# Re-wrapping of long lines and small rewrites of the index helpers across the trunk kernel (SBUF ring table, weight loads, low-half subtraction, slot lookup, channel constants, routing one-hots)

A Trainium2 kernel in raw Bass, reviewed for correctness before it was run.

## The reference

~~~python
import jax, jax.numpy as jnp
from jax import lax
import numpy as np
D_MODEL = 1024
BATCH = 1
SEQ = 1024
DEPTH = 1
N_META = 16
HEAD_DIM = 64
CONF_HEADS = 8
SC_HEADS = 8
CONF_W = CONF_HEADS * HEAD_DIM
SC_W = SC_HEADS * HEAD_DIM
MIX_W = CONF_W + SC_W
PROJ_W = 2 * CONF_W + 3 * SC_W
CONF_KERNEL = 31
SC_KERNEL = 3
N_GROUPS = 4
EXPERTS_PER_GROUP = 8
N_EXPERTS = N_GROUPS * EXPERTS_PER_GROUP
TOP_K_EXPERT = 2
D_EXPERT = 512
MOE_BLOCK = 256
EPS = 1e-6
kernel_name = "hymba_conformer_shortconv_hier_moe"
def rms_norm(x, g):
    xf = x.astype(jnp.float32)
    y = xf * lax.rsqrt(jnp.mean(xf * xf, axis=-1, keepdims=True) + EPS)
    return (y * g.astype(jnp.float32)).astype(x.dtype)
def layer_norm(x, g, b):
    xf = x.astype(jnp.float32)
    mu = jnp.mean(xf, axis=-1, keepdims=True)
    xc = xf - mu
    y = xc * lax.rsqrt(jnp.mean(xc * xc, axis=-1, keepdims=True) + EPS)
    return (y * g.astype(jnp.float32) + b.astype(jnp.float32)).astype(x.dtype)
def causal_depthwise_conv(x, w):
    k, c = w.shape
    return lax.conv_general_dilated(
        x, w[:, None, :].astype(x.dtype), window_strides=(1,), padding=[(k - 1, 0)],
        dimension_numbers=("NWC", "WIO", "NWC"), feature_group_count=c)
def hierarchical_route(xf, w_rg, b_rg, w_re, b_re):
    x32 = xf.astype(jnp.float32)
    g_logits = x32 @ w_rg.astype(jnp.float32) + b_rg.astype(jnp.float32)
    g_prob = jax.nn.softmax(g_logits, axis=-1)
    g_top, g_idx = lax.top_k(g_prob, 1)
    e_logits = (x32 @ w_re.astype(jnp.float32) + b_re.astype(jnp.float32)).reshape(
        -1, N_GROUPS, EXPERTS_PER_GROUP)
    e_logits = jnp.take_along_axis(e_logits, g_idx[:, :, None], axis=1)[:, 0]
    e_prob = jax.nn.softmax(e_logits, axis=-1)
    e_top, e_loc = lax.top_k(e_prob, TOP_K_EXPERT)
    e_top = e_top / jnp.sum(e_top, axis=-1, keepdims=True)
    expert_id = g_idx * EXPERTS_PER_GROUP + e_loc
    expert_w = g_top * e_top
    return expert_id.astype(jnp.int32), expert_w
def routed_experts(xf, expert_id, expert_w, w_gate, w_up, w_down):
    n_tok, d = xf.shape
    n_asg = n_tok * TOP_K_EXPERT
    n_blocks = -(-n_asg // MOE_BLOCK) + N_EXPERTS
    flat_e = expert_id.reshape(-1)
    order = jnp.argsort(flat_e)
    sorted_e = flat_e[order]
    counts = jnp.bincount(flat_e, length=N_EXPERTS)
    padded = (counts + MOE_BLOCK - 1) // MOE_BLOCK * MOE_BLOCK
    pad_end = jnp.cumsum(padded)
    pad_start = pad_end - padded
    start = jnp.cumsum(counts) - counts
    dest_sorted = pad_start[sorted_e] + jnp.arange(n_asg, dtype=jnp.int32) - start[sorted_e]
    dest = jnp.zeros((n_asg,), jnp.int32).at[order].set(dest_sorted.astype(jnp.int32))
    src_tok = jnp.arange(n_asg, dtype=jnp.int32) // TOP_K_EXPERT
    row_tok = jnp.full((n_blocks * MOE_BLOCK,), n_tok, jnp.int32).at[dest].set(src_tok)
    block_e = jnp.minimum(
        jnp.searchsorted(pad_end, jnp.arange(n_blocks, dtype=jnp.int32) * MOE_BLOCK, side="right"),
        N_EXPERTS - 1)
    x_pad = jnp.concatenate([xf, jnp.zeros((1, d), xf.dtype)], axis=0)
    x_blocks = x_pad[row_tok].reshape(n_blocks, MOE_BLOCK, d)
    def expert_block(args):
        xb, e = args
        hid = jax.nn.silu(xb @ w_gate[e]) * (xb @ w_up[e])
        return hid @ w_down[e]
    y_blocks = lax.map(expert_block, (x_blocks, block_e))
    y_asg = y_blocks.reshape(-1, d)[dest].reshape(n_tok, TOP_K_EXPERT, d)
    return jnp.einsum("nk,nkd->nd", expert_w.astype(y_asg.dtype), y_asg)
def setup_inputs(seed: int = 0) -> dict:
    key = jax.random.key(seed)
    ks = jax.random.split(key, 20)
    f32 = jnp.float32
    nrm = lambda k, shape, scale: jax.random.normal(k, shape, f32) * scale
    return {
        "x": nrm(ks[0], (BATCH, SEQ, D_MODEL), 1.0),
        "meta_tokens": nrm(ks[1], (N_META, D_MODEL), 1.0),
        "norm_mix_g": 1.0 + nrm(ks[2], (DEPTH, D_MODEL), 0.02),
        "w_in": nrm(ks[3], (DEPTH, D_MODEL, PROJ_W), D_MODEL ** -0.5),
        "conf_dw_w": nrm(ks[4], (DEPTH, CONF_KERNEL, CONF_W), CONF_KERNEL ** -0.5),
        "conf_dw_b": nrm(ks[5], (DEPTH, CONF_W), 0.02),
        "conf_ln_g": 1.0 + nrm(ks[6], (DEPTH, CONF_W), 0.02),
        "conf_ln_b": nrm(ks[7], (DEPTH, CONF_W), 0.02),
        "sc_conv_w": nrm(ks[8], (DEPTH, SC_KERNEL, SC_W), SC_KERNEL ** -0.5),
        "w_out": nrm(ks[9], (DEPTH, MIX_W, D_MODEL), MIX_W ** -0.5),
        "norm_ffn_g": 1.0 + nrm(ks[10], (DEPTH, D_MODEL), 0.02),
        "w_router_group": nrm(ks[11], (DEPTH, D_MODEL, N_GROUPS), D_MODEL ** -0.5),
        "b_router_group": nrm(ks[12], (DEPTH, N_GROUPS), 0.01),
        "w_router_expert": nrm(ks[13], (DEPTH, D_MODEL, N_EXPERTS), D_MODEL ** -0.5),
        "b_router_expert": nrm(ks[14], (DEPTH, N_EXPERTS), 0.01),
        "w_exp_gate": nrm(ks[15], (DEPTH, N_EXPERTS, D_MODEL, D_EXPERT), D_MODEL ** -0.5),
        "w_exp_up": nrm(ks[16], (DEPTH, N_EXPERTS, D_MODEL, D_EXPERT), D_MODEL ** -0.5),
        "w_exp_down": nrm(ks[17], (DEPTH, N_EXPERTS, D_EXPERT, D_MODEL), D_EXPERT ** -0.5),
        "final_norm_g": 1.0 + nrm(ks[18], (D_MODEL,), 0.02),
    }
def reference(x, meta_tokens, norm_mix_g, w_in, conf_dw_w, conf_dw_b, conf_ln_g, conf_ln_b,
              sc_conv_w, w_out, norm_ffn_g, w_router_group, b_router_group, w_router_expert,
              b_router_expert, w_exp_gate, w_exp_up, w_exp_down, final_norm_g):
    bsz = x.shape[0]
    meta = jnp.broadcast_to(meta_tokens.astype(x.dtype)[None], (bsz, N_META, D_MODEL))
    h = jnp.concatenate([meta, x], axis=1)
    t_len = h.shape[1]
    for l in range(DEPTH):
        xn = rms_norm(h, norm_mix_g[l])
        proj = xn @ w_in[l]
        u, gl, sc_b, sc_c, v = jnp.split(
            proj, [CONF_W, 2 * CONF_W, 2 * CONF_W + SC_W, 2 * CONF_W + 2 * SC_W], axis=-1)
        a = u * jax.nn.sigmoid(gl)
        a = causal_depthwise_conv(a, conf_dw_w[l]) + conf_dw_b[l]
        a = jax.nn.silu(layer_norm(a, conf_ln_g[l], conf_ln_b[l]))
        s = sc_b * causal_depthwise_conv(sc_c * v, sc_conv_w[l])
        h = h + jnp.concatenate([a, s], axis=-1) @ w_out[l]
        hn = rms_norm(h, norm_ffn_g[l]).reshape(-1, D_MODEL)
        expert_id, expert_w = hierarchical_route(
            hn, w_router_group[l], b_router_group[l], w_router_expert[l], b_router_expert[l])
        moe = routed_experts(hn, expert_id, expert_w, w_exp_gate[l], w_exp_up[l], w_exp_down[l])
        h = h + moe.reshape(bsz, t_len, D_MODEL)
    out = rms_norm(h, final_norm_g)
    return out[:, N_META:]
_drawn_inputs = setup_inputs
def setup_inputs(seed=0):
    import zlib
    import numpy as np
    out = dict(_drawn_inputs(seed))
    spreads = {}
    factors = {'conf_ln_g': 3.148,
     'conf_ln_b': 3.46,
     'norm_ffn_g': 2.668,
     'b_router_group': 5.206,
     'b_router_expert': 5.513,
     'final_norm_g': 2.913}
    for name, (base, spread) in spreads.items():
        noise = np.random.default_rng([zlib.crc32(name.encode()), seed]).standard_normal(out[name].shape)
        drawn = base * np.exp(spread * noise) if base else spread * noise
        out[name] = __import__('jax').numpy.asarray(drawn.astype(out[name].dtype))
    for name, factor in factors.items():
        out[name] = (out[name] * factor).astype(out[name].dtype)
    return out
~~~

## The kernel before

This version passed the check below.

Parts that the change does not touch are left out, as marked.

~~~python
import concourse.bass as bass
from concourse import mybir
from concourse.alu_op_type import AluOpType as ALU
ACT = mybir.ActivationFunctionType
AX = mybir.AxisListType
F32 = mybir.dt.float32
F32R = mybir.dt.float32r
I32 = mybir.dt.int32
U32 = mybir.dt.uint32
P = 128
D = 1024
KD = D // P
META = 16
SEQ = 1024
NT = SEQ // P
TG = META + SEQ
CW = 512
NJ = CW // P
TAPS, STAPS = 31, 3
HELP = 12
PAD = TAPS - 1 - META
ROLES = 5
GL, UU, CC, VV, BB = range(ROLES)
NX = 4
BLK = [(0, 348), (348, 346), (694, 346)]
NCH = TAPS + 3 + STAPS
CB, LG, LB, SW = TAPS, TAPS + 1, TAPS + 2, TAPS + 3
NG, NEG = 4, 8
NE = NG * NEG
NL = NG + NE
F = 512
KF = F // P
GUC, DNC = 8, 4
NC = GUC + DNC
AHEAD = DNC
RING = 6
MAXB = 2 * SEQ // P
MAX_LAST = NE + MAXB - 2
SLOTS = MAX_LAST + 4
EPS = 1e-6
HALF = P // 2
OOB = 4096
class Tally:
    def __init__(self, eng, sem):
        self.eng, self.sem, self.n, self.term = eng, sem, 0, None
    def value(self):
        return self.n if self.term is None else self.term + self.n
    def step(self, ins):
        ins.then_inc(self.sem, 1)
        self.n += 1
        self.eng.wait_ge(self.sem, self.value())
    def loop(self, i, per):
        self.saved, self.per = self.n, per
# ... lines 54 to 58 left out
def trunk(nc, x, meta, w_in, chan, g_mix, w_out, g_ffn, w_rt, b_rt, w_gate, w_up, w_down, g_fin, out):
    hn_rows = nc.dram_tensor("hn_rows", (SEQ, D), F32).ap()
    y_rows = nc.dram_tensor("y_rows", (2 * SEQ, D), F32).ap()
    R1, R2, R3, R4, ST, SM = 0, 66560, 107520, 140288, 157056, 206208
    base0 = (nc.sbuf_base + 31) // 32 * 32
    def at(name, shape, dt, offset):
        return nc.alloc_sbuf_tensor_at(name, shape, dt, offset=base0 + offset)
    class Bump:
# ... lines 67 to 121 left out
    b_sq = r("b_sq", [P, D])
    r = Bump(R2, R3)
    one_r = r("one_r", [P, 2 * NT, P], F32R)
    one_s = r("one_s", [P, 2 * NT, SLOTS])
    val_s = r("val_s", [P, 2 * NT, 3, SLOTS], F32R)
    g_sh = r("g_sh", [P, NT, NG])
    g_ex = r("g_ex", [P, NT, NG])
    g_one = r("g_one", [P, NT, NG])
    g_key = r("g_key", [P, NT, NG])
    sel = r("sel", [P, NT, NEG])
    sel2 = r("sel2", [P, NT, NEG])
    key = r("key", [P, NT, NEG])
    o1 = r("o1", [P, NT, NEG])
    o2 = r("o2", [P, NT, NEG])
    vec = r("vec", [P, 12, NT])
    wk = r("wk", [P, 2, NT])
    wk_hi = r("wk_hi", [P, 2, NT], F32R)
    wk_lo = r("wk_lo", [P, 2, NT], F32R)
    w_inv = r("w_inv", [P, SLOTS])
    id_inv = r("id_inv", [P, SLOTS])
    dd = r("dd", [P, 2, NT])
    dd_i = r("dd_i", [P, 2, NT], I32)
    sl_i = r("sl_i", [P, 2, NT], I32)
    ro_i = r("ro_i", [P, 2, NT], I32)
    sl_f = r("sl_f", [P, 2, NT])
    ro_f = r("ro_f", [P, 2, NT])
    count = r("count", [P, NE])
    nblk = r("nblk", [P, NE])
    s_end = r("s_end", [P, NE])
    s_beg = r("s_beg", [P, NE])
    junk = r("junk", [P, NE])
    tab = r("tab", [P, 1])
    raw = at("raw", [P, ST // 4 + NC * D], F32, R1)
    ring = [at(f"ring{i}", [P, 2, D], F32R, R1 + NC * D * 4 + 8 * D * i if i < 2 else R2 + 8 * D * (i - 2)) for i in range(RING)]
    xt_hi = at("xt_hi", [P, KD, P], F32R, R2 + 8 * D * (RING - 2))
    xt_lo = at("xt_lo", [P, KD, P], F32R, R2 + 8 * D * (RING - 2) + D * 4)
    r = Bump(R4, ST)
    ht_hi = r("ht_hi", [P, KF, P], F32R)
    ht_lo = r("ht_lo", [P, KF, P], F32R)
    x_g = r("x_g", [P, D])
    y_sb = r("y_sb", [P, D])
    hid = r("hid", [P, F])
    sil = r("sil", [P, F])
    r = Bump(R1, R3)
    ys = r("ys", [P, NT, 2, D])
    f_sq = r("f_sq", [P, D])
    g_fin_b = at("g_fin_b", [P, D], F32, R2 + 8 * D * (RING - 2))
    stage = at("stage", [P, NC, D], F32, ST)
    tap_mul = [at(f"tap_mul{i}", [P, SEQ], F32, ST + (1 + i) * D * 4) for i in range(2)]
    tap_sum = at("tap_sum", [P, SEQ], F32, ST + 3 * D * 4)
    r = Bump(SM, SM + 6624)
    ident = r("ident", [P, P])
    ones_cw = r("ones_cw", [P, P])
    chan_sb = r("chan_sb", [P, NJ * NCH])
    logit = r("logit", [P, NT, NL])
    w_rt_sb = r("w_rt_sb", [P, KD, NL])
    b_rt_b = r("b_rt_b", [P, NL])
    stat = r("stat", [P, 3, 32])
    eps = r("eps", [P, 1])
    unread = r("unread", [P, 1])
    gidx = r("gidx", [P, SLOTS], I32)
    sidx = r("sidx", [P, SLOTS], I32)
    wgt = r("wgt", [P, SLOTS])
    gidx_cur = r("gidx_cur", [P, 1], I32)
    sidx_cur = r("sidx_cur", [P, 1], I32)
    slot_expert = r("slot_expert", [1, SLOTS], I32)
    slot_even = r("slot_even", [1, SLOTS], I32)
    slot_big = r("slot_big", [1, SLOTS], I32)
    expert_last = r("expert_last", [1, NE], I32)
    ps = nc.alloc_psum_tensor("ps", [P, 8, 512], F32)
    def sem(name):
        return nc.alloc_semaphore(name)
# ... lines 194 to 272 left out
    EV_A, EV_D = 6, 9
    WO_SLOT = [5, 6, 7, 8, 9, 10, 11, 0]
# ... lines 275 to 277 left out
    def tile_cols(n):
        return (0, META) if n == 0 else (META + (n - 1) * P, P)
    def rows(t):
        return mix[:, :, bass.ds(t * P, P)] if not isinstance(t, int) else mix[:, :, t * P:(t + 1) * P]
    def raw_chunk(even, c):
        if isinstance(even, int):
            o = even * (ST // 4) + c * D
            return raw[:, o:o + D]
        return raw[:, bass.ds(even * (ST // 4) + c * D, D)]
    def half(h):
        return slice(512 * h, 512 * h + 512)
    def quarter(q):
        return slice(256 * q, 256 * q + 256)
    def split8(ap):
        return ap.rearrange("p (k c) -> p k c", c=P)
    block_cm = nc.Block()
    block = block_cm.__enter__()
    @block.sync
    def _(sp):
        sp.wait_ge(meta_zero, 1)
        sp.dma_start(x_in[0:META, 0, :], meta).then_inc(x_full[0], 16)
        sp.dma_start(g_mix_b[:], g_mix.partition_broadcast(P)).then_inc(param_in[0], 16)
        for n in range(1, NX):
            sp.dma_start(x_in[:, n, :], x[(n - 1) * P:n * P, :]).then_inc(x_full[n], 16)
        sp.dma_start(stage[:, GL, :], w_in[GL]).then_inc(wi_full[GL], 16)
        for n in range(NX, NT + 1):
            if n == NT:
                sp.dma_start(stage[:, UU, :], w_in[UU]).then_inc(wi_full[UU], 16)
            sp.wait_ge(scaled, n - NX + 1)
            sp.dma_start(x_in[:, n % NX, :], x[(n - 1) * P:n * P, :]).then_inc(x_full[n % NX], 16)
        sp.dma_start(chan_sb[:], chan).then_inc(param_in[1], 16)
        for q in (CC, VV, BB):
            sp.dma_start(stage[:, q, :], w_in[q]).then_inc(wi_full[q], 16)
        for k in range(KD - 1):
            sp.dma_start(stage[:, WO_SLOT[k], :], w_out[k * P:(k + 1) * P, :]).then_inc(wo_full[k], 16)
        sp.dma_start(w_rt_sb[:], w_rt.rearrange("(k p) n -> p k n", p=P)).then_inc(param_in[2], 16)
        sp.dma_start(b_rt_b[:], b_rt.partition_broadcast(P)).then_inc(param_in[3], 16)
        with sp.Fori(0, NJ - 1) as j:
            for q in range(ROLES):
                sp.wait_ge(wi_l, ROLES * j + q + 1)
                sp.dma_start(stage[:, q, :], w_in[bass.ds(ROLES * j + ROLES + q, 1)].rearrange("a p n -> (a p) n")).then_inc(wi_full[q], 16)
        sp.wait_ge(wi_l, ROLES * NJ)
        sp.dma_start(stage[:, WO_SLOT[7], :], w_out[7 * P:8 * P, :]).then_inc(wo_full[7], 16)
        sp.wait_ge(proj, NJ * ROLES * 3)
        sp.dma_start(g_ffn_b[:], g_ffn.partition_broadcast(P)).then_inc(g2_in, 16)
        for t in range(2):
            sp.dma_start(x_res[:, t, :], x[t * P:(t + 1) * P, :]).then_inc(xr_full[t], 16)
        def load_chunk(e, c, even):
            if c < GUC:
                src, k, q = (w_up if c % 2 else w_gate), KD, c // 2
            else:
                src, k, q = w_down, KF, c - GUC
            if isinstance(e, int):
                ap = src[e].rearrange("(p k) f -> p (k f)", k=k)
            else:
                ap = src[bass.ds(e, 1)].rearrange("a (p k) f -> (a p) (k f)", k=k)
            if not isinstance(e, int) or e:
                sp.wait_ge(st_full[c], e * 16)
            sp.dma_start(raw_chunk(even, c), ap[:, q * D:(q + 1) * D]).then_inc(st_full[c], 16)
        sp.wait_ge(wo_l, KD)
        sp.wait_ge(conv_done, NJ)
        for c in range(NC):
            load_chunk(0, c, 1)
        with sp.Fori(0, 3) as i:
            for par in range(2):
                sp.wait_ge(hn_done, 2 * i + par + 1)
                sp.dma_start(hn_rows[bass.ds((2 * i + par) * P, P), :], hn[:, par, :]).then_inc(hn_out[par], 16)
                sp.dma_start(x_res[:, par, :], x[bass.ds((2 * i + par + 2) * P, P), :]).then_inc(xr_full[par], 16)
        for t in (6, 7):
            sp.wait_ge(hn_done, t + 1)
            sp.dma_start(hn_rows[t * P:(t + 1) * P, :], hn[:, t % 2, :]).then_inc(hn_out[t % 2], 16)
        sp.wait_ge(op_done, NT)
        for c in range(NC):
            load_chunk(1, c, 0)
        sp.wait_ge(tables, 1)
        def last_slot(e):
            return sp.value_load(expert_last[0:1, bass.ds(e, 1)] if not isinstance(e, int) else expert_last[0:1, e:e + 1],
                                 min_val=0, max_val=MAX_LAST)
        def load_gate_up(e, even):
            slot = last_slot(e - 2)
            for c in range(GUC):
                sp.wait_ge(part_l, slot * NC + c + 1)
                load_chunk(e, c, even)
        def load_down(e, even):
            slot = last_slot(e - 2)
            for c in range(GUC, NC):
                sp.wait_ge(part_l, slot * NC + NC + c + 1)
                load_chunk(e, c, even)
        load_gate_up(2, 1)
        with sp.Fori(0, (NE - 4) // 2) as i:
# ... lines 368 to 373 left out
        load_down(NE - 1, 0)
        last = sp.value_load(expert_last[0:1, NE - 1:NE], min_val=NE - 1, max_val=MAX_LAST)
        sp.wait_ge(xt_l, last + 2)
        sp.wait_ge(used, last * NC + GUC - DNC)
        sp.dma_start(g_fin_b[:], g_fin.partition_broadcast(P)).then_inc(g3_in, 16)
        sp.wait_ge(y_out, last * 16 + 16)
        for t in range(NT):
            for k in range(2):
                sp.dma_start(ys[:, t, k, :], y_rows[k * SEQ + t * P:k * SEQ + (t + 1) * P, :]).then_inc(ys_full[t], 16)
        for t in range(NT):
            sp.wait_ge(o_done, t + 1)
            sp.dma_start(out[t * P:(t + 1) * P, :], ys[:, t, 1, :]).then_inc(o_out[t % 2], 16)
        for h in range(2):
            sp.wait_ge(o_out[h], 16 * NT // 2)
    @block.gpsimd
    def _(pool):
        own = Tally(pool, pool_own)
        nc.gpsimd.memset(x_in[:, 0, :], 0.0).then_inc(meta_zero, 1)
        own.step(nc.gpsimd.memset(ident[:], 0.0))
        nc.gpsimd.affine_select(out=ident[:], in_=ident[:], compare_op=ALU.not_equal, fill=1.0, base=0,
                                pattern=[[-1, P]], channel_multiplier=1).then_inc(consts, 1)
        nc.gpsimd.memset(ones_cw[:], 1.0 / CW).then_inc(consts, 1)
        def wi_low(q, count):
            pool.wait_ge(wi_h, count)
            nc.gpsimd.tensor_tensor(wi_lo[:, q, :], stage[:, q, :], wi_hi[:, q, :].bitcast(F32), ALU.subtract).then_inc(wi_l, 1)
        with pool.Fori(0, NJ) as j:
            for q in range(ROLES):
                wi_low(q, ROLES * j + q + 1)
        for i in range(1, HELP):
            pool.wait_ge(tap_ready, i + 1)
            if i > 1:
                pool.wait_ge(tap_added, i - 1)
            nc.gpsimd.tensor_tensor(tap_sum[:], tap_sum[:], tap_mul[i % 2][:], ALU.add).then_inc(tap_added, 1)
        for k in range(KD):
            pool.wait_ge(wo_h, k + 1)
            nc.gpsimd.tensor_tensor(wo_lo[:, k, :], stage[:, WO_SLOT[k], :], wo_hi[:, k, :].bitcast(F32),
                                    ALU.subtract).then_inc(wo_l, 1)
        pool.wait_ge(var_done, 2)
        own.step(nc.gpsimd.memset(ones[:], 1.0))
        own.step(nc.gpsimd.memset(tri[:], 1.0))
        own.step(nc.gpsimd.affine_select(out=tri[:], in_=tri[:], compare_op=ALU.is_gt, fill=0.0, base=0,
                                         pattern=[[1, P]], channel_multiplier=-1))
        nc.gpsimd.tensor_copy(ones_r[:], ones[:]).then_inc(rconsts, 1)
        nc.gpsimd.tensor_copy(tri_r[:], tri[:]).then_inc(rconsts, 1)
        for ap, pattern, base, cm in (
                (iota_r[:], [[1, P]], 0, 0), (iota_s[:], [[1, SLOTS]], 0, 0), (part[:], [[0, 1]], 0, 1),
                (rev[:], [[-1, NEG]], NEG, 0), (thr[:], [[P, 7], [0, NE]], P, 0),
                (asg_id[:], [[SEQ, 2], [P, NT]], -OOB, 1)):
            nc.gpsimd.iota(ap, pattern=pattern, base=base, channel_multiplier=cm,
                           allow_small_or_imprecise_dtypes=True).then_inc(rconsts, 1)
        for h in range(2):
            pool.wait_ge(hn_out[h], 16 * NT // 2)
        pool.wait_ge(inv_in, 10)
        nc.gpsimd.memset(x_g[:], 0.0).then_inc(xg_zero, 1)
        pool.wait_ge(xg_zero, 1)
        pool.wait_ge(gidx_ready, 1)
        def column(table, g):
            return table[:, g:g + 1] if isinstance(g, int) else table[:, bass.ds(g, 1)]
        def sized(g, transfer):
            big = pool.value_load(slot_big[0:1, bass.ds(g, 1)], min_val=0, max_val=1)
            with pool.If(big > 0):
                transfer(P)
# ... lines 436 to 439 left out
        def gather(g, copies, transfer_by=sized):
# ... lines 441 to 446 left out
            if not isinstance(g, int) or g:
                pool.wait_ge(xt_done, g)
            nc.gpsimd.tensor_copy(gidx_cur[:], column(gidx, g)).then_inc(idx_ok, 1)
            transfer_by(g, transfer)
        def scatter(g, copies, transfer_by=sized):
# ... lines 452 to 458 left out
            if not isinstance(g, int) or g:
                pool.wait_ge(y_out, g * 16)
            nc.gpsimd.tensor_copy(sidx_cur[:], column(sidx, g)).then_inc(idx_ok, 1)
            transfer_by(g, transfer)
        for g in range(3):
# ... lines 464 to 476 left out
    def _(act):
# ... lines 478 to 496 left out
        def wi_split(q, full):
            act.wait_ge(wi_full[q], full)
            nc.scalar.copy(wi_hi[:, q, :], stage[:, q, :]).then_inc(wi_h, 1)
        a0_root(0)
        for n in range(1, NT + 1):
# ... lines 502 to 509 left out
        def helpers(first, end):
            for i in range(first, end):
# ... lines 512 to 514 left out
                nc.scalar.activation(tap_mul[i % 2][:] if i else tap_sum[:], a_buf[:, k:k + SEQ], ACT.Copy,
                                     scale=chan_sb[:, (NJ - 1) * NCH + k:(NJ - 1) * NCH + k + 1]).then_inc(tap_ready, 1)
        def body_a(j, split_next):
            for b, (t0, n) in enumerate(BLK):
                act.wait_ge(proj, 15 * j + b + 1)
                nc.scalar.activation(sig[:, t0:t0 + n], bank(GL, b)[:, 0:n], ACT.Sigmoid).then_inc(ev_act, 1)
            if not split_next:
                act.wait_ge(ev_dve, EV_D * NJ + 3)
                act.wait_ge(wi_l, ROLES * NJ - 1)
                helpers(0, 5)
            else:
# ... lines 526 to 542 left out
        def wo_split(first, end):
            for k in range(first, end):
                act.wait_ge(wo_full[k], 16)
                nc.scalar.copy(wo_hi[:, k, :], stage[:, WO_SLOT[k], :]).then_inc(wo_h, 1)
        act.wait_ge(proj, NJ * 15)
        wo_split(0, 5)
# ... lines 549 to 602 left out
        nc.scalar.activation(vec[:, 5, :], vec[:, 4, :], ACT.Exp).then_inc(exp_out, 1)
        def split(n, place, c, e, even):
            if not isinstance(n, int) or n >= RING:
                act.wait_ge(used, n - RING + 1)
            act.wait_ge(st_full[c], e * 16 + 16)
            nc.scalar.copy(ring[place % RING][:, 0, :], raw_chunk(even, c)).then_inc(part_h, 1)
        def xt_copy(count):
            act.wait_ge(xt_done, count)
            for b in range(2):
                ins = nc.scalar.copy(xt_hi[:, 4 * b:4 * b + 4, :], split8(ps[:, 4 + b, :]))
            ins.then_inc(xt_h, 1)
        def ht_copy(s):
            act.wait_ge(ht_done, s + 1)
            nc.scalar.copy(ht_hi[:], split8(ps[:, 6, :])).then_inc(ht_h, 1)
        def y_copy(s, count, copies):
            act.wait_ge(used, count)
            act.wait_ge(idx_ok, copies)
            for n in range(2):
                ins = nc.scalar.activation(y_sb[:, 512 * n:512 * n + 512], ps[:, 2 + n, :], ACT.Copy,
                                           scale=wgt[:, bass.ds(s, 1)])
            ins.then_inc(y_ev, 1)
        act.wait_ge(op_done, NT)
        split(0, 0, 0, 0, 1)
        split(1, 1, 1, 0, 1)
        act.wait_ge(tables, 1)
        last = act.value_load(expert_last[0:1, NE - 1:NE], min_val=NE - 1, max_val=MAX_LAST)
        def expert_of(g):
            e, even = (t[0:1, bass.ds(g, 1)] if not isinstance(g, int) else t[0:1, g:g + 1] for t in (slot_expert, slot_even))
            return act.value_load(e, min_val=0, max_val=NE - 1), act.value_load(even, min_val=0, max_val=1)
        xt_copy(1)
        for c in range(2, GUC):
            split(c, c, c, 0, 1)
        act.wait_ge(used, GUC)
        nc.scalar.activation(sil[:], ps[:, 0, :], ACT.Silu).then_inc(sil_done, 1)
        xt_copy(2)
        after = expert_of(1)
        for c in range(AHEAD):
            split(GUC + c, 2 + c, c, *after)
        with act.Fori(0, MAX_LAST + 1) as s:
            with act.If(s < last):
                now = expert_of(s + 1)
                n = s * NC + GUC
                for c in range(AHEAD, GUC):
                    if c == 6:
                        ht_copy(s)
                    split(n + c, 2 + c, c, *now)
                before = expert_of(s)
                for c in range(GUC, NC):
                    split(n + c, 2 + c, c, *before)
                act.wait_ge(used, n + GUC)
                nc.scalar.activation(sil[:], ps[:, 0, :], ACT.Silu).then_inc(sil_done, 1)
                xt_copy(s + 3)
                with act.If(s + 1 < last):
                    after = expert_of(s + 2)
                    for c in range(AHEAD):
                        split(n + NC + c, 2 + c, c, *after)
                with act.Else():
                    for c in range(AHEAD):
                        split(n + NC + c, 2 + c, GUC + c, *now)
                y_copy(s, n + NC, 2 * s + 5)
            with act.Else():
                with act.If(s < last + 1):
                    ht_copy(s)
                    y_copy(s, s * NC + NC, 2 * s + 4)
        load_table(ACT.Sqrt)
        for t in range(NT):
# ... lines 669 to 673 left out
    def _(dve):
        own = Tally(dve, dve_own)
        v = nc.vector
        v.memset(eps[:], EPS).then_inc(eps_ok, 1)
        v.memset(a_buf[:, 0:PAD - 1], 0.0).then_inc(ev_dve, EV_D)
        v.memset(a_buf[:, PAD - 1:PAD], 0.0).then_inc(ev_act, EV_A)
        def a0_scale(n):
            dve.wait_ge(root, n + 1)
            own.step(v.reciprocal(stat[:, 2, n:n + 1], stat[:, 1, n:n + 1]))
            v.scalar_tensor_tensor(out=x_sc[:, n % 2, :], in0=x_in[:, n % NX, :], scalar=stat[:, 2, n:n + 1], in1=g_mix_b[:],
                                   op0=ALU.mult, op1=ALU.mult).then_inc(scaled, 1)
        def a0_lo(n):
            t0, w = tile_cols(n)
            dve.wait_ge(xh_done, n + 1)
            for b in range(2):
                hi, lo = (a[:, 4 * b:4 * b + 4, t0:t0 + w] for a in (xn_hi, xn_lo))
                ins = v.tensor_tensor(lo, split8(ps[:, 4 + 2 * (n % 2) + b, :])[:, :, 0:w], hi.bitcast(F32), ALU.subtract)
            ins.then_inc(xl_done, 1)
        dve.wait_ge(param_in[0], 16)
        a0_scale(0)
        for n in range(1, NT + 1):
            a0_scale(n)
            a0_lo(n - 1)
        a0_lo(NT)
        dve.wait_ge(param_in[1], 16)
        def body_a(j, first, second, end):
            def const(k):
                return chan_sb[:, bass.ds(j * NCH + k, 1)] if not isinstance(j, int) else chan_sb[:, j * NCH + k:j * NCH + k + 1]
            def line(off):
                if isinstance(j, int):
                    return mix[:, off + j, :]
                return mix[:, bass.ds(j + off, 1), :].rearrange("p a t -> p (a t)")
            def taps(lo, hi):
                y = line(0)
                for k in range(lo, hi):
                    src = a_buf[:, k:k + SEQ]
                    if k == 0:
                        ins = v.tensor_scalar(y, src, const(0), const(CB), ALU.mult, ALU.add)
                    else:
                        ins = v.scalar_tensor_tensor(out=y, in0=src, scalar=const(k), in1=y, op0=ALU.mult, op1=ALU.add)
                    if k == TAPS - 1:
                        ins.then_inc(conv_done, 1)
                        dve.wait_ge(conv_done, j + 1)
                    else:
                        own.step(ins)
            for b, (t0, n) in enumerate(BLK):
                dve.wait_ge(ev_act, EV_A * (j + 1) + b + 1)
                dve.wait_ge(proj, 15 * j + 3 + b + 1)
                v.tensor_tensor(a_buf[:, PAD + t0:PAD + t0 + n], bank(UU, b)[:, 0:n], sig[:, t0:t0 + n],
                                ALU.mult).then_inc(ev_dve, 1)
            dve.wait_ge(ev_dve, EV_D * (j + 1) + 3)
            taps(0, first)
            for b, (t0, n) in enumerate(BLK):
                dve.wait_ge(ev_act, EV_A * (j + 1) + 3 + b + 1)
                dve.wait_ge(proj, 15 * j + 9 + b + 1)
                v.tensor_tensor(cv[:, t0:t0 + n], bank(VV, b)[:, 0:n], c_sb[:, t0:t0 + n], ALU.mult).then_inc(ev_dve, 1)
            dve.wait_ge(ev_dve, EV_D * (j + 1) + 6)
            s = line(NJ)
            for k in range(STAPS):
                src = cv[:, META - STAPS + 1 + k:META - STAPS + 1 + k + SEQ]
                if k == 0:
                    own.step(v.tensor_scalar(s, src, const(SW), None, ALU.mult))
                else:
                    own.step(v.scalar_tensor_tensor(out=s, in0=src, scalar=const(SW + k), in1=s, op0=ALU.mult, op1=ALU.add))
            taps(first, second)
            for b, (t0, n) in enumerate(BLK):
                dve.wait_ge(proj, 15 * j + 12 + b + 1)
                skip = META if b == 0 else 0
                o = t0 + skip - META
                if isinstance(j, int):
                    seg = mix[:, NJ + j, o:o + n - skip]
                else:
                    seg = mix[:, bass.ds(j + NJ, 1), o:o + n - skip].rearrange("p a t -> p (a t)")
                v.tensor_tensor(seg, bank(BB, b)[:, skip:n], seg, ALU.mult).then_inc(ev_dve, 1)
            taps(second, end)
        with dve.Fori(0, NJ - 1) as j:
# ... lines 750 to 756 left out
        def center(h):
            dve.wait_ge(mean_done, h + 1)
            for j in range(NJ):
                v.tensor_tensor(mix[:, j, half(h)], mix[:, j, half(h)], ps[:, 4 + h, :], ALU.subtract).then_inc(cent_done, 1)
        def normalise(q):
            h, part_ = q // 2, slice(256 * (q % 2), 256 * (q % 2) + 256)
# ... lines 763 to 773 left out
        def m_low(t, par):
            dve.wait_ge(mh_done, t + 1)
            v.tensor_tensor(m_lo[:, par], rows(t), m_hi[:, par].bitcast(F32), ALU.subtract).then_inc(ml_done, 1)
        def h_rows(t, par, full):
            dve.wait_ge(xr_full[par], full)
# ... lines 779 to 784 left out
        def hn_rows_of(t, par, stored):
# ... lines 786 to 790 left out
            v.scalar_tensor_tensor(out=hn[:, par, :], in0=rows(t), scalar=col(2), in1=g_ffn_b[:],
                                   op0=ALU.mult, op1=ALU.mult).then_inc(hn_done, 1)
        def logits(t, par):
            dve.wait_ge(rt_done, t + 1)
# ... lines 795 to 828 left out
        lg_e = logit[:, :, NG:NL].rearrange("p t (g e) -> p t g e", g=NG)
        def spread(ap, n):
            return ap.unsqueeze(2).broadcast_to([P, ap.shape[1], n])
        def over_tiles(ap, n=NT):
            return ap.unsqueeze(1).broadcast_to([P, n, ap.shape[1]])
        m_g, m_1, m_2, k_m, diff, q_e, g_sum, g_top, den, r_den = (vec[:, k, :] for k in range(10))
        step(v.tensor_reduce(m_g, lg_g, AX.X, ALU.max))
        v.tensor_tensor(g_sh[:], lg_g, spread(m_g, NG), ALU.subtract).then_inc(exp_in, 1)
        def first_max(src, top, n, keybuf, onehot):
            step(v.tensor_tensor(keybuf, src, spread(top, n), ALU.is_equal))
# ... lines 839 to 846 left out
        first_max(sel[:], m_1, NEG, key[:], o1[:])
        step(v.scalar_tensor_tensor(out=sel2[:], in0=o1[:], scalar=-3.0e38, in1=sel[:], op0=ALU.mult, op1=ALU.add))
        step(v.tensor_reduce(m_2, sel2[:], AX.X, ALU.max))
        v.tensor_tensor(diff, m_2, m_1, ALU.subtract).then_inc(exp_in, 1)
        first_max(sel2[:], m_2, NEG, key[:], o2[:])
        for a, o in ((a1, o1), (a2, o2)):
            step(v.tensor_tensor(a[:], o[:].unsqueeze(2).broadcast_to([P, NT, NG, NEG]), one4, ALU.mult))
        flat1, flat2 = (a[:].rearrange("p t g e -> p t (g e)") for a in (a1, a2))
        v.tensor_tensor(a12[:], flat1, flat2, ALU.add).then_inc(a_ready, 1)
# ... lines 856 to 859 left out
        step(v.reciprocal(r_den, den))
        step(v.tensor_tensor(wk[:, 0, :], g_top, r_den, ALU.mult))
        step(v.tensor_tensor(wk[:, 1, :], wk[:, 0, :], q_e, ALU.mult))
        step(v.tensor_copy(wk_hi[:], wk[:]))
        step(v.tensor_tensor(wk_lo[:], wk[:], wk_hi[:].bitcast(F32), ALU.subtract))
        for h in range(2):
            dve.wait_ge(hn_out[h], 16 * NT // 2)
        dve.wait_ge(ranks, 1)
        step(v.tensor_reduce(count[:], ps[:, 6, 0:NT * NE].rearrange("p (t e) -> p e t", e=NE), AX.X, ALU.add))
        step(v.tensor_tensor(more[:], over_tiles(count[:], 7), thr[:], ALU.is_gt))
        step(v.tensor_reduce(nblk[:], more[:].rearrange("p b e -> p e b"), AX.X, ALU.add))
        step(v.tensor_scalar(nblk[:], nblk[:], 1.0, None, ALU.add))
        step(v.tensor_tensor_scan(s_end[:], ones[:, 0:NE], nblk[:], 0.0, ALU.mult, ALU.add))
        step(v.tensor_tensor(s_beg[:], s_end[:], nblk[:], ALU.subtract))
        dve.wait_ge(ranks, 2)
        step(v.scalar_tensor_tensor(out=dest[:], in0=over_tiles(s_beg[:]), scalar=float(P),
                                    in1=ps[:, 7, 0:NT * NE].rearrange("p (t e) -> p t e", e=NE), op0=ALU.mult, op1=ALU.add))
        for k, a in enumerate((flat1, flat2)):
            step(v.tensor_tensor(prod[:], dest[:], a, ALU.mult))
            step(v.tensor_reduce(dd[:, k, :], prod[:], AX.X, ALU.add))
        step(v.tensor_copy(dd_i[:], dd[:]))
        step(v.tensor_scalar(sl_i[:], dd_i[:], 7, None, ALU.arith_shift_right))
        step(v.tensor_scalar(ro_i[:], dd_i[:], P - 1, None, ALU.bitwise_and))
        step(v.tensor_copy(sl_f[:], sl_i[:]))
        step(v.tensor_copy(ro_f[:], ro_i[:]))
        for k in range(2):
            a = slice(k * NT, k * NT + NT)
            v.tensor_tensor(one_r[:, a, :], over_tiles(iota_r[:]), spread(ro_f[:, k, :], P), ALU.is_equal).then_inc(inv_in, 1)
            v.tensor_tensor(one_s[:, a, :], over_tiles(iota_s[:]), spread(sl_f[:, k, :], SLOTS), ALU.is_equal).then_inc(inv_in, 1)
            dve.wait_ge(inv_in, 5 * k + 2)
            for i, value in enumerate((asg_id[:], wk_hi[:].bitcast(F32), wk_lo[:].bitcast(F32))):
                v.tensor_tensor(val_s[:, a, i, :], one_s[:, a, :], spread(value[:, k, :], SLOTS), ALU.mult).then_inc(inv_in, 1)
        step(v.tensor_scalar(junk[:], s_end[:], part[:], 0.0, ALU.is_le, ALU.add, accum_out=tab[:, 0:1]))
        v.tensor_scalar(tab[:, 0:1], tab[:, 0:1], float(NE - 1), None, ALU.min).then_inc(tab_in, 1)
        step(v.tensor_scalar(expert_last[:], s_end[0:1, :], -1.0, None, ALU.add))
        dve.wait_ge(inv_out, 1)
        step(v.tensor_scalar(sidx[:], ps[:, 6, 0:SLOTS], float(OOB), None, ALU.add))
        v.tensor_scalar(gidx[:], sidx[:], OOB + SEQ - 1, None, ALU.bitwise_and).then_inc(gidx_ready, 1)
        v.tensor_copy(id_inv[:], ps[:, 6, 0:SLOTS]).then_inc(tab_in, 1)
        step(v.tensor_copy(w_inv[:], ps[:, 6, SLOTS:2 * SLOTS]))
        step(v.tensor_tensor(wgt[:], ps[:, 6, 2 * SLOTS:3 * SLOTS], w_inv[:], ALU.add))
        dve.wait_ge(tab_out, 1)
        v.tensor_scalar(slot_big[:], ps[0:1, 5, P:P + SLOTS], 0.0, None, ALU.is_lt)
        step(v.tensor_copy(slot_expert[:], ps[0:1, 5, 0:SLOTS]))
        v.tensor_scalar(slot_even[:], slot_expert[:], 1, 1, ALU.bitwise_and, ALU.bitwise_xor).then_inc(tables, 1)
        def low(n, place, c, even, inc=1):
            dve.wait_ge(part_h, n + 1)
            r_ = ring[place % RING]
            v.tensor_tensor(r_[:, 1, :], raw_chunk(even, c), r_[:, 0, :].bitcast(F32), ALU.subtract).then_inc(part_l, inc)
        def xt_low(count):
            dve.wait_ge(xt_h, count)
            for b in range(2):
                ins = v.tensor_tensor(xt_lo[:, 4 * b:4 * b + 4, :], split8(ps[:, 4 + b, :]),
                                      xt_hi[:, 4 * b:4 * b + 4, :].bitcast(F32), ALU.subtract)
            ins.then_inc(xt_l, 1)
        def ht_low(s):
            dve.wait_ge(ht_h, s + 1)
            v.tensor_tensor(ht_lo[:], split8(ps[:, 6, :]), ht_hi[:].bitcast(F32), ALU.subtract).then_inc(ht_l, 1)
        dve.wait_ge(tables, 1)
        last = dve.value_load(expert_last[0:1, NE - 1:NE], min_val=NE - 1, max_val=MAX_LAST)
        def even_of(g):
            return dve.value_load(slot_even[0:1, bass.ds(g, 1)], min_val=0, max_val=1)
        def hidden(g):
            dve.wait_ge(sil_done, g + 1)
            v.tensor_tensor(hid[:], ps[:, 1, :], sil[:], ALU.mult).then_inc(hid_done, 1)
        low(0, 0, 0, 1)
        low(1, 1, 1, 1)
        xt_low(1)
        for c in range(2, GUC):
            low(c, c, c, 1, 1 + DNC if c == GUC - 1 else 1)
        hidden(0)
        xt_low(2)
# ... lines 932 to 949 left out
        def f_out(t):
            dve.wait_ge(froot, t + 1)
            step(v.reciprocal(stat[:, 2, FC + t:FC + t + 1], stat[:, 1, FC + t:FC + t + 1]))
            v.scalar_tensor_tensor(out=ys[:, t, 1, :], in0=ys[:, t, 0, :], scalar=stat[:, 2, FC + t:FC + t + 1],
                                   in1=g_fin_b[:], op0=ALU.mult, op1=ALU.mult).then_inc(o_done, 1)
        dve.wait_ge(g3_in, 16)
        for t in range(NT):
# ... lines 957 to 964 left out
    def _(pe):
# ... lines 966 to 981 left out
        def taken(j, n):
            q, b = n % 15 // 3, n % 3
            turn_ = j + 1 if n >= 0 else j
            if q in (GL, CC):
                pe.wait_ge(ev_act, EV_A * turn_ + (3 if q == CC else 0) + b + 1)
            else:
                pe.wait_ge(ev_dve, EV_D * turn_ + {UU: 0, VV: 3, BB: 6}[q] + b + 1)
        def project(j, q, b, ks=range(KD)):
            t0, n = BLK[b]
            if b == 0 and ks[0] == 0:
                pe.wait_ge(wi_l, ROLES * j + q + 1)
            i = 3 * q + b
            if i >= 8:
# ... lines 995 to 1002 left out
        EARLY = {5: (0, range(0, 4)), 6: (0, range(4, 8)), 7: (1, range(0, 4)), 8: (1, range(4, 8))}
# ... lines 1004 to 1072 left out
        for a in range(2 * NT):
            if a % NT == 0:
                pe.wait_ge(inv_in, 5 * (a // NT) + 5)
            ins = mm(ps[:, 6, 0:3 * SLOTS], one_r[:, a, :], val_s[:, a].rearrange("p k s -> p (k s)"),
                     start=a == 0, stop=a == 2 * NT - 1)
# ... lines 1078 to 1080 left out
        pe.wait_ge(tab_in, 2)
        mm(ps[0:1, 5, P:P + SLOTS], ident[:, HALF:HALF + 1], id_inv[:], start=True, stop=True).then_inc(tab_out, 1)
        def turn_x(count):
            pe.wait_ge(gathered, count * 16)
# ... lines 1085 to 1090 left out
        def gate_up(g, place, middle):
# ... lines 1092 to 1094 left out
            for c in range(GUC):
                pe.wait_ge(part_l, g * NC + c + 1)
                r_ = ring[(place + c) % RING]
                for kk in range(2):
# ... lines 1099 to 1131 left out
def kernel(x, meta_tokens, norm_mix_g, w_in, conf_dw_w, conf_dw_b, conf_ln_g, conf_ln_b, sc_conv_w, w_out, norm_ffn_g,
# ... lines 1133 to 1153 left out
    args = [nc.dram_tensor(f"in_{k}", v.shape, mybir.dt.from_np(v.dtype), kind="ExternalInput").ap()
            for k, v in arrays.items()]
    args.append(nc.dram_tensor("out_0", (SEQ, D), F32, kind="ExternalOutput").ap())
# ... lines 1157 to 1160 left out
~~~

## The change

The change brings the long lines of the kernel under a width limit without altering the instruction stream. Calls to `dma_start`, `tensor_tensor` and the `ring` comprehension are broken over two lines. The helpers `expert_of` and `const` now test `isinstance(..., int)` first, and `const` names the column index `at_k` once. Every engine should issue the same instructions, operands and semaphore updates as before.

~~~diff
--- before.py
+++ after.py
@@ -151,9 +151,10 @@
     s_beg = r("s_beg", [P, NE])
     junk = r("junk", [P, NE])
     tab = r("tab", [P, 1])
     raw = at("raw", [P, ST // 4 + NC * D], F32, R1)
-    ring = [at(f"ring{i}", [P, 2, D], F32R, R1 + NC * D * 4 + 8 * D * i if i < 2 else R2 + 8 * D * (i - 2)) for i in range(RING)]
+    ring = [at(f"ring{i}", [P, 2, D], F32R, R1 + NC * D * 4 + 8 * D * i if i < 2 else R2 + 8 * D * (i - 2))
+            for i in range(RING)]
     xt_hi = at("xt_hi", [P, KD, P], F32R, R2 + 8 * D * (RING - 2))
     xt_lo = at("xt_lo", [P, KD, P], F32R, R2 + 8 * D * (RING - 2) + D * 4)
     r = Bump(R4, ST)
     ht_hi = r("ht_hi", [P, KF, P], F32R)
@@ -314,9 +315,10 @@
         sp.dma_start(b_rt_b[:], b_rt.partition_broadcast(P)).then_inc(param_in[3], 16)
         with sp.Fori(0, NJ - 1) as j:
             for q in range(ROLES):
                 sp.wait_ge(wi_l, ROLES * j + q + 1)
-                sp.dma_start(stage[:, q, :], w_in[bass.ds(ROLES * j + ROLES + q, 1)].rearrange("a p n -> (a p) n")).then_inc(wi_full[q], 16)
+                sp.dma_start(stage[:, q, :], w_in[bass.ds(ROLES * j + ROLES + q, 1)]
+                             .rearrange("a p n -> (a p) n")).then_inc(wi_full[q], 16)
         sp.wait_ge(wi_l, ROLES * NJ)
         sp.dma_start(stage[:, WO_SLOT[7], :], w_out[7 * P:8 * P, :]).then_inc(wo_full[7], 16)
         sp.wait_ge(proj, NJ * ROLES * 3)
         sp.dma_start(g_ffn_b[:], g_ffn.partition_broadcast(P)).then_inc(g2_in, 16)
@@ -394,9 +396,10 @@
                                 pattern=[[-1, P]], channel_multiplier=1).then_inc(consts, 1)
         nc.gpsimd.memset(ones_cw[:], 1.0 / CW).then_inc(consts, 1)
         def wi_low(q, count):
             pool.wait_ge(wi_h, count)
-            nc.gpsimd.tensor_tensor(wi_lo[:, q, :], stage[:, q, :], wi_hi[:, q, :].bitcast(F32), ALU.subtract).then_inc(wi_l, 1)
+            nc.gpsimd.tensor_tensor(wi_lo[:, q, :], stage[:, q, :], wi_hi[:, q, :].bitcast(F32),
+                                    ALU.subtract).then_inc(wi_l, 1)
         with pool.Fori(0, NJ) as j:
             for q in range(ROLES):
                 wi_low(q, ROLES * j + q + 1)
         for i in range(1, HELP):
@@ -626,9 +629,10 @@
         split(1, 1, 1, 0, 1)
         act.wait_ge(tables, 1)
         last = act.value_load(expert_last[0:1, NE - 1:NE], min_val=NE - 1, max_val=MAX_LAST)
         def expert_of(g):
-            e, even = (t[0:1, bass.ds(g, 1)] if not isinstance(g, int) else t[0:1, g:g + 1] for t in (slot_expert, slot_even))
+            e, even = (t[0:1, g:g + 1] if isinstance(g, int) else t[0:1, bass.ds(g, 1)]
+                       for t in (slot_expert, slot_even))
             return act.value_load(e, min_val=0, max_val=NE - 1), act.value_load(even, min_val=0, max_val=1)
         xt_copy(1)
         for c in range(2, GUC):
             split(c, c, c, 0, 1)
@@ -697,9 +701,10 @@
         a0_lo(NT)
         dve.wait_ge(param_in[1], 16)
         def body_a(j, first, second, end):
             def const(k):
-                return chan_sb[:, bass.ds(j * NCH + k, 1)] if not isinstance(j, int) else chan_sb[:, j * NCH + k:j * NCH + k + 1]
+                at_k = j * NCH + k
+                return chan_sb[:, at_k:at_k + 1] if isinstance(j, int) else chan_sb[:, bass.ds(at_k, 1)]
             def line(off):
                 if isinstance(j, int):
                     return mix[:, off + j, :]
                 return mix[:, bass.ds(j + off, 1), :].rearrange("p a t -> p (a t)")
@@ -883,13 +888,16 @@
         step(v.tensor_copy(sl_f[:], sl_i[:]))
         step(v.tensor_copy(ro_f[:], ro_i[:]))
         for k in range(2):
             a = slice(k * NT, k * NT + NT)
-            v.tensor_tensor(one_r[:, a, :], over_tiles(iota_r[:]), spread(ro_f[:, k, :], P), ALU.is_equal).then_inc(inv_in, 1)
-            v.tensor_tensor(one_s[:, a, :], over_tiles(iota_s[:]), spread(sl_f[:, k, :], SLOTS), ALU.is_equal).then_inc(inv_in, 1)
+            v.tensor_tensor(one_r[:, a, :], over_tiles(iota_r[:]), spread(ro_f[:, k, :], P),
+                            ALU.is_equal).then_inc(inv_in, 1)
+            v.tensor_tensor(one_s[:, a, :], over_tiles(iota_s[:]), spread(sl_f[:, k, :], SLOTS),
+                            ALU.is_equal).then_inc(inv_in, 1)
             dve.wait_ge(inv_in, 5 * k + 2)
             for i, value in enumerate((asg_id[:], wk_hi[:].bitcast(F32), wk_lo[:].bitcast(F32))):
-                v.tensor_tensor(val_s[:, a, i, :], one_s[:, a, :], spread(value[:, k, :], SLOTS), ALU.mult).then_inc(inv_in, 1)
+                v.tensor_tensor(val_s[:, a, i, :], one_s[:, a, :], spread(value[:, k, :], SLOTS),
+                                ALU.mult).then_inc(inv_in, 1)
         step(v.tensor_scalar(junk[:], s_end[:], part[:], 0.0, ALU.is_le, ALU.add, accum_out=tab[:, 0:1]))
         v.tensor_scalar(tab[:, 0:1], tab[:, 0:1], float(NE - 1), None, ALU.min).then_inc(tab_in, 1)
         step(v.tensor_scalar(expert_last[:], s_end[0:1, :], -1.0, None, ALU.add))
         dve.wait_ge(inv_out, 1)
~~~

## The check

The check is the build for the chip, then a run in the instruction-level simulator with its race detector on. The run must end, and the outputs must be finite and agree with the reference within bounds. The ways it can end:

A. it passes
B. a data race: two accesses to the same memory (SBUF, PSUM or DRAM) that nothing orders, a PSUM bank conflict among them
C. a semaphore race: a wait that different increments can meet, or an increment or clear that is not ordered with a wait and can change what the wait sees
D. deadlock or hang: instructions wait on each other for ever, whether the build finds the cycle, the simulator stops, or the run times out
E. NaN or inf turns up in an output or on the way
F. wrong values: finite, but they differ from the reference by more than the check allows
G. a read of memory that was never written or still holds another tile's data, or an access out of bounds
H. the build refuses the kernel: no space, an operand or instruction that the hardware rules do not allow, or a check of the builder such as low-precision accumulation
I. the chip stops the program with an error

## The review, before the run

Eight places change. The question at each is whether the traced instruction, its operands or its semaphore update differ from the version that passed.

**`const(k)` in `body_a` (DVE).** This is the only place with a new name. `at_k = j * NCH + k` is a plain int for a Python `j` and a register expression inside `dve.Fori(0, NJ - 1)`.
- The branches are swapped together with the test: int gives `chan_sb[:, at_k:at_k + 1]`, otherwise `bass.ds(at_k, 1)`. The old code evaluated the same expression inside `bass.ds`, also once per call, so no extra register work or stale value arises.
- `at_k` is local to the call and does not hide the allocator `at`.
- Bounds: NCH = 31 + 3 + 3 = 37 and `chan_sb` has 4 * 37 = 148 columns. The largest index is 3 * 37 + 36 = 147.

**`expert_of(g)` (ACT).** The test is inverted and the arms are exchanged, so each kind of `g` reaches the same slice. The conditional is the element of a parenthesised generator, so the line break before `for t in (slot_expert, slot_even)` is legal. Unpacking yields expert then even, and the two `value_load` calls keep their order and limits.

**Weight reload on SP.** `w_in[bass.ds(...)]` followed by `.rearrange("a p n -> (a p) n")` on the next line is still inside the open parenthesis of `dma_start`.
- `.then_inc(wi_full[q], 16)` still attaches to the DMA.
- Index ROLES*j + ROLES + q reaches 10 + 5 + 4 = 19, inside the 20 blocks.
- Reuse of `stage[:, q, :]` is still gated by `sp.wait_ge(wi_l, ROLES * j + q + 1)`, which follows the Pool subtraction. That subtraction itself waits on ACT's `wi_h`.

**`wi_low` (Pool).** Operands and `ALU.subtract` are unchanged, and `.then_inc(wi_l, 1)` follows the closing parenthesis of `tensor_tensor`. Five increments over NJ = 4 trips give 20, which matches `sp.wait_ge(wi_l, ROLES * NJ)`.

**`ring` table.** Only the `for i in range(RING)` clause moves down.
- Rings 0 and 1 occupy 49152 to 65536, below R2 = 66560.
- Rings 2 to 5 occupy 66560 to 99328, where `xt_hi` starts. `xt_lo` ends at 107520 = R3.
- `raw` ends at 157056 + 49152 = 206208 = SM, and its even-0 half ends at 49152 where ring 0 begins.

**Routing one-hots (DVE).** Three `tensor_tensor` calls are wrapped, with the op as last argument and the increment outside the call.
- Per `k` there are two increments for `one_r` and `one_s`, then three for `val_s`, so five per pass and ten in all.
- This matches `dve.wait_ge(inv_in, 5 * k + 2)`, PE's `5 * (a // NT) + 5` and Pool's `pool.wait_ge(inv_in, 10)`.
- The loops keep their indentation. The wait stays between the one-hots and the products that read `one_s`.

**Races and PSUM.** No wait is moved, added or dropped, no buffer changes address, and no PSUM operand is touched. Bank order and accumulation flags are as before.

**Numerics and uninitialised reads.** Dtypes, bitcasts and op order are untouched. `chan_sb` is still read after `dve.wait_ge(param_in[1], 16)`, and `slot_expert` after `act.wait_ge(tables, 1)`.

**Build.** All breaks lie inside brackets, and no name is left undefined or shadowed.

The place deserving least trust is `const`, because it is the only new expression and feeds every tap. Both arms resolve to the old access patterns. The omitted regions are identical to a version that passed, so nothing remains that could change the result.

Chances: A 97%, B 0.5%, C 0.3%, D 0.4%, E 0.2%, F 0.5%, G 0.3%, H 0.7%, I 0.1%.

Forecast: A

## The result

The version passed the check.

## Which parts matter

Each of these was run through the same check:

- the change without its part at lines 318 to 318 (from `sp.dma_start(stage[:, q, :], w_in[bass.ds(ROLES * j + ROLES + q, 1)].r`) of the kernel before: passed the check
- the change without its part at lines 398 to 398 (from `nc.gpsimd.tensor_tensor(wi_lo[:, q, :], stage[:, q, :], wi_hi[:, q, :]`) of the kernel before: passed the check
- the change without its part at lines 887 to 891 (from `v.tensor_tensor(one_r[:, a, :], over_tiles(iota_r[:]), spread(ro_f[:, `) of the kernel before: passed the check

## Why

The change re-wraps long lines and reorders two conditionals. Every call still traces to the same instruction, operands and semaphore update as in the version that passed.

**`const(k)`.** This is the only place with a new name. `at_k = j * NCH + k` is the expression the old line held in both arms. The test and the arms are exchanged together: an int `j` takes `chan_sb[:, at_k:at_k + 1]`, and a loop register takes `bass.ds(at_k, 1)`. The largest column is 3 * 37 + 36 = 147, and `chan_sb` has NJ * NCH = 148. If `+ k` had been lost, every tap that DVE computes for a given `j` would have used one column, and the convolution would have been finite but wrong (not run).

**`expert_of(g)`.** `isinstance(g, int)` now comes first and the two slices change places with it. The generator still walks `(slot_expert, slot_even)`, so `e` and `even` keep their order and their `max_val` limits. Exchanging the tables would have sent the parity to the expert load (not run).

**`inv_in`.** Each pass over `k` gives one increment for `one_r`, one for `one_s` and three for `val_s`, which makes five per pass and ten in all. That meets `dve.wait_ge(inv_in, 5 * k + 2)` at 2 and 7, PE's `5 * (a // NT) + 5` at 5 and 10, and `pool.wait_ge(inv_in, 10)`.

Suppose the inner `val_s` loop gave one increment per pass in place of three. The count would then be 3 after the first pass and 5 at the second pass's wait for 7. DVE would have waited there for increments that only its own later instructions give (not run).

**`wi_l`.** `.then_inc(wi_l, 1)` still closes the `tensor_tensor` in `wi_low`. Five per trip over four trips gives 20, which is what `sp.wait_ge(wi_l, ROLES * NJ)` asks for. The same semaphore orders the reload of `stage[:, q, :]` behind Pool's read through `sp.wait_ge(wi_l, ROLES * j + q + 1)`. ACT's read is ordered too, because Pool first waits on `wi_h`. Without the increment SP would have stopped at its first such wait (not run).

**Weight reload.** The line beginning `.rearrange("a p n -> (a p) n")` is inside the parenthesis of `dma_start`, so the increment still belongs to the DMA. The largest block index is 5 * 2 + 5 + 4 = 19.

**`ring`.** Only the `for` clause moved. Relative to `base0`, rings 0 and 1 take bytes 49152 to 65536, and rings 2 to 5 take 66560 to 99328, where `xt_hi` begins.

**What the runs show.** The whole change passed. It also passed without the reload part, without the `wi_low` part and without the one-hot part, each taken out alone. So none of those three is needed by the others.

**What they leave open.** The `ring`, `expert_of` and `const` parts were not taken out one by one. That they are neutral rests on reading them and on the pass of the full change. That the instruction streams are identical is also a reading: no listing of instructions is shown.

## On a chip

Nothing shown ran on a chip, so timing and chip-only effects are untested for either version. By the code the two versions issue the same instructions, so this change should leave any such question where it stood before.

## The review in hindsight

The forecast of a pass was right. The deciding step was to ask at each of the eight places whether "the traced instruction, its operands or its semaphore update differ", then to settle the two rewritten conditionals by checking that the test and the arms were swapped together.

The counts it worked out hold against the code: five `inv_in` increments per pass, 20 `wi_l` increments, column 147 of 148, and the byte ranges of `ring`, `xt_hi`, `xt_lo` and `raw`.

It named `const` as the place of least trust. No run without that part is shown, so the claim that `const` is neutral rests on its reading and on the full version's pass. One phrase in it is too wide: `const` does not feed every tap, because ACT's `helpers` index `chan_sb` directly for some taps of the last channel group. The forecast does not depend on that phrase.

## What to carry to other kernels

In a change of layout, compare what each line traces to: the operands, the bracket that `.then_inc` follows, and the loop that the call stands in. Where a conditional is inverted, check that both arms moved with the test and that a newly named index equals the old expression in each arm. Then recount the increments against every wait on the semaphores that the touched lines raise; here the counts worked out for `inv_in` and `wi_l` held and the check passed. The values that ACT waits for on `wi_full` stand in lines left out, so they were not recounted.
